# A change to a kernel

A Trainium2 kernel in raw Bass. Each change is traced through the code before it is run; then its result is given, and at the end why.

## The inputs

From the reference program:

~~~python
D_MODEL = 1024
BATCH = 1
SEQ = 2048
DEPTH = 1
POOL_WIDTH = 256
POOL_GROUPS = 4
POOL_WINDOWS = (2, 4, 8, 16)
POOL_GROUP_DIM = POOL_WIDTH // POOL_GROUPS
HGRN_HEADS = 4
HGRN_DK = 64
HGRN_DV = 64
HGRN_WIDTH = HGRN_HEADS * HGRN_DV
HGRN_CHUNK = 64
MIN_F = 1e-20
CONV_WIDTH = 256
CONV_K = 3
DIFF_HEADS = 4
DIFF_DH = 64
DIFF_WIDTH = DIFF_HEADS * 2 * DIFF_DH
Q_BLOCK = 128
N_BRANCH = 4
EPS = 1e-6
NEG = -1e30
IN_SPLITS = (
    POOL_WIDTH, POOL_WIDTH,
    HGRN_HEADS * HGRN_DK, HGRN_HEADS * HGRN_DK, HGRN_WIDTH, HGRN_WIDTH,
    CONV_WIDTH, CONV_WIDTH, CONV_WIDTH, CONV_WIDTH,
    DIFF_WIDTH, DIFF_WIDTH, DIFF_WIDTH, DIFF_WIDTH,
    N_BRANCH * D_MODEL,
)
D_IN = sum(IN_SPLITS)
IN_OFFSETS = tuple(int(v) for v in np.cumsum(IN_SPLITS)[:-1])
kernel_name = "hybrid_pool_hgrn2_conv_diffattn_block"
_drawn_inputs = setup_inputs
def setup_inputs(seed: int = 0) -> dict:
    key = jax.random.key(seed)
    ks = jax.random.split(key, 20)
    def nrm(k, shape, s):
        return jax.random.normal(k, shape, jnp.float32) * s
    D = D_MODEL
    return {
        "x": nrm(ks[0], (BATCH, SEQ, D), 1.0),
        "c": nrm(ks[1], (BATCH, D), 1.0),
        "w_ada": nrm(ks[2], (DEPTH, D, 3 * D), 0.5 * D ** -0.5),
        "b_ada": nrm(ks[3], (DEPTH, 3 * D), 0.02),
        "g_pre": 1.0 + nrm(ks[4], (DEPTH, D), 0.1),
        "g_post": 1.0 + nrm(ks[5], (DEPTH, D), 0.1),
        "w_in": nrm(ks[6], (DEPTH, D, D_IN), D ** -0.5),
        "pool_w": nrm(ks[7], (DEPTH, POOL_GROUPS, POOL_GROUP_DIM, POOL_GROUP_DIM), POOL_GROUP_DIM ** -0.5),
        "pool_scale": 1.0 + nrm(ks[8], (DEPTH, POOL_WIDTH), 0.1),
        "hgrn_lb": nrm(ks[9], (DEPTH, HGRN_HEADS * HGRN_DK), 1.0),
        "hgrn_norm": 1.0 + nrm(ks[10], (DEPTH, HGRN_DV), 0.1),
        "conv_w": nrm(ks[11], (DEPTH, CONV_K, CONV_WIDTH), CONV_K ** -0.5),
        "diff_lam": nrm(ks[12], (DEPTH, 4, DIFF_DH), 0.1),
        "diff_norm": 1.0 + nrm(ks[13], (DEPTH, 2 * DIFF_DH), 0.1),
        "w_merge_pool": nrm(ks[14], (DEPTH, POOL_WIDTH, D), POOL_WIDTH ** -0.5),
        "w_merge_hgrn": nrm(ks[15], (DEPTH, HGRN_WIDTH, D), HGRN_WIDTH ** -0.5),
        "w_merge_conv": nrm(ks[16], (DEPTH, CONV_WIDTH, D), CONV_WIDTH ** -0.5),
        "w_merge_diff": nrm(ks[17], (DEPTH, DIFF_WIDTH, D), DIFF_WIDTH ** -0.5),
        "w_out": nrm(ks[18], (DEPTH, D, D), D ** -0.5),
    }
def setup_inputs(seed=0):
    import zlib
    import numpy as np
    out = dict(_drawn_inputs(seed))
    spreads = {}
    factors = {'pool_scale': 4.326, 'hgrn_norm': 3.684, 'diff_lam': 8.0, 'diff_norm': 4.211}
    for name, (base, spread) in spreads.items():
        noise = np.random.default_rng([zlib.crc32(name.encode()), seed]).standard_normal(out[name].shape)
        drawn = base * np.exp(spread * noise) if base else spread * noise
        out[name] = __import__('jax').numpy.asarray(drawn.astype(out[name].dtype))
    for name, factor in factors.items():
        out[name] = (out[name] * factor).astype(out[name].dtype)
    return out
~~~

## The kernel

This version passes the check below. Parts that the changes do not touch are left out, as marked.

~~~python
import numpy as np
import concourse.bass as bass
from concourse import mybir
from contextlib import ExitStack
F32 = mybir.dt.float32
F32R = mybir.dt.float32r
U8 = mybir.dt.uint8
ACT = mybir.ActivationFunctionType
ALU = mybir.AluOpType
AX = mybir.AxisListType
P = 128
D = 1024
T = 2048
KD = D // P
KH = KD // 2
TG = 512
# ... lines 17 to 34 left out
TH = T // HALVES
PAIR_COLS = (24, 20, 28, 30, 32, 34, 26, 22) + (4, 6, 8, 0, 2, 10, 12, 14, 16, 18) + tuple(range(36, 68, 2))
NU = len(PAIR_COLS)
UNITS = HALVES * NU
PER = 7
PRODUCTS = PER * UNITS
KEPT = PER * NU
SLOTS = PRODUCTS + 10
LEAD, RING = 3, 4
LOW_BY_VECTOR, LOW_BY_POOL = (0, 2, 3, 6), (1, 4, 5)
# ... lines 45 to 53 stand in the diff
BEGIN = ((39, 2), (279, 1))
MIX_BASE = [130 + 12 * i for i in range(8)] + [372 + 25 * i // 2 for i in range(8)]
def column(u):
    return PAIR_COLS[u % NU]
def kind(u):
    col = column(u)
    if col >= MIX_TILES or col < LOCAL_TILES:
        return "plain"
    return {20: "q", 24: "k", 28: "v", 32: "gate"}[col - col % 4]
def where(u, b):
    return column(u) + b // 2, TH * (u // NU) + TG * (b in (1, 2))
class Counts:
    def __init__(self):
        self.o_free, self.hb_free, self.index = {}, {}, {}
        self.low_index, self.turn_index = {}, {}
        o, hb, last = [0] * 4, [0] * 2, [None] * 4
        self.o_total, self.hb_total, self.low_total = {}, {}, {}
        p = low = turned = 0
        for u in range(UNITS):
            for b in OUT_SLOT:
                self.o_free[u, b] = last[b]
                what = kind(u)
                if what != "plain":
                    self.index[u, b] = p
                    self.hb_free[p] = hb[p % 2], low
                if what in ("plain", "gate", "k", "q"):
                    o[b] += 16
                    last[b] = ("stored", o[b])
# ... lines 82 to 86 left out
                if what == "v":
                    self.turn_index[u, b] = turned
                    turned += 1
                    last[b] = ("turned", turned)
# ... lines 91 to 99 left out
def trunk(nc, x, c, w_ada, b_ada, g_pre, g_post, w_in, consts, diff_lam, diff_norm, hgrn_lb, hgrn_norm, conv_w, pool_w, pool_scale,
          hT, wS, post_d, qB, kT, vT, gS, pT, gT, yT, w_merge, wmP):
    with ExitStack() as ctx:
        def sem(name):
            return ctx.enter_context(nc.semaphore(name))
        def tensors(stack, tag):
            return lambda name, shape, dt=F32: stack.enter_context(nc.sbuf_tensor(tag + name, shape, dt))
        def banks(stack, tag):
            return lambda name, shape: stack.enter_context(nc.psum_tensor(tag + name, shape, F32))
        sb = tensors(ctx, "")
        h_hi, h_lo = [sb("h_hi0", [P, KH, TG], F32R)], [sb("h_lo0", [P, KH, TG], F32R)]
        with ExitStack() as zero:
            ada = [zero.enter_context(nc.sbuf_tensor(f"A_ada{k}", [P, 2 * D], F32)) for k in range(KD)]
        h_hi += [sb(f"h_hi{j}", [P, KH, TG], F32R) for j in range(1, PER)]
        h_lo += [sb(f"h_lo{j}", [P, KH, TG], F32R) for j in range(1, PER)]
        w1 = sb("w1", [P, KH, 2 * P])
        w2 = [sb(f"w2_{j}", [P, KH, 2 * P]) for j in range(2)]
        s2, s3 = sb("s2", [P, KH, P]), sb("s3", [P, KH, P])
        w_both = [sb(f"w_both{j}", [P, 2, KH, P], F32R) for j in range(RING)]
# ... lines 119 to 121 left out
        ident = sb("ident", [P, P])
        S = sb("S", [P, 2, P])
# ... lines 124 to 126 left out
        norm_h = sb("norm_h", [P, 1])
        lb = sb("lb", [P, 2])
        omlb = sb("omlb", [P, 2])
        conv_c = sb("conv_c", [P, 3, 2])
        pool_sc = sb("pool_sc", [P, 2])
        inv_count = sb("inv_count", [P, 2])
        gb = [ctx.enter_context(nc.psum_tensor(f"gb{j}", [P, TG], F32)) for j in range(2)]
        with ExitStack() as first:
            sb, ps = tensors(first, "A_"), banks(first, "A_")
            x_all = sb("x_all", [P, 8, D])
# ... lines 137 to 143 stand in the diff
            lam_in, lam_p = sb("lam_in", [P, 4, DH]), sb("lam_p", [P, 2, DH])
            lam_s = sb("lam_s", [P, 2])
            lb_x, lb_e = sb("lb_x", [P, 2]), sb("lb_e", [P, 2])
            all_ones, ones = sb("all_ones", [P, P]), sb("ones", [P, 1])
# ... lines 148 to 153 stand in the diff
            h12, h22, t2 = two(0), two(2), two(4)
            operand = (h11, h21, t2, h11, h12, h22, h21)
            row_in, row = ada_acc[:, 0:D], ada_acc[:, D:2 * D]
            rows = [x_all[:, 6 + t, :] for t in range(2)]
        with ExitStack() as second:
            sb, ps = tensors(second, "C_"), banks(second, "C_")
            PROBS = 6
            prob = [sb(f"prob{j}", [P, 2, TG]) for j in range(PROBS)]
            at = [sb(f"at{j}", [P, 4, P]) for j in range(2)]
            ks = sb("ks", [P, 2, T], F32R)
            v_tok = sb("v_tok", [P, NT, P])
            QT = 3
# ... lines 166 to 181 left out
        with ExitStack() as third:
# ... lines 183 to 193 left out
            X, QX = sb("X", [P, 2, NL, P]), sb("QX", [P, 2, NL, P])
# ... lines 195 to 221 left out
        dchain, achain, pchain = sem("dchain"), sem("achain"), sem("pchain")
# ... lines 223 to 234 left out
        sig_ready, sag_sig, sigc_ready, sigg_ready = (sem("B_" + n) for n in ("sig_ready", "sag_sig", "sigc_ready", "sigg_ready"))
        clipped, logged, scanned, decayed = (sem("B_" + n) for n in ("clipped", "logged", "scanned", "decayed"))
        q_ready, eb_ready, kt_ready, qe_ready = (sem("B_" + n) for n in ("q_ready", "eb_ready", "kt_ready", "qe_ready"))
        spread, xready, prep0, prep1 = (sem("B_" + n) for n in ("spread", "x_ready", "prep0", "prep1"))
        t_done, r_done, o_done, n_done = (sem("B_" + n) for n in ("t_done", "r_done", "o_done", "n_done"))
        tok_ready, picked, state_done, osq_ready = (sem("B_" + n) for n in ("tok_ready", "picked", "state_done", "osq_ready"))
        root_ready, fin_done, pooled, sag_ready = (sem("B_" + n) for n in ("root_ready", "fin_done", "pooled", "sag_ready"))
        yp_ready, yc_ready = sem("B_yp_ready"), sem("B_yc_ready")
        yh_stored, yp_stored, yc_stored = sem("B_yh_stored"), sem("B_yp_stored"), sem("B_yc_stored")
        start = []
# ... lines 245 to 253 stand in the diff
        turned, h_by_v, h_by_a = sem_a("turned"), sem_a("h_by_vector"), sem_a("h_by_scalar")
        t1_made, t2_made, t3_made, t4_made = (sem_a(n) for n in ("t1_made", "t2_made", "t3_made", "t4_made"))
        h11_stored, h21_stored, h_stored = sem_a("h11_stored"), sem_a("h21_stored"), sem_a("h_stored")
        lam_summed, lam_exp, lam_done, lb_sub, lb_exp = (sem_a(n) for n in ("lam_summed", "lam_exp", "lam_done", "lb_sub", "lb_exp"))
        row_loaded, row_used = sem_a("row_loaded"), sem_a("row_used")
        rows_in, row_summed, post_ready, post_stored = (sem_a(n) for n in ("rows_in", "row_summed", "post_ready", "post_stored"))
        def evicted(half, q):
            if q in EVICT_V[half]:
                return h_by_v, half * len(EVICT_V[0]) + EVICT_V[half].index(q) + 1
            return h_by_a, half * len(EVICT_A[0]) + EVICT_A[half].index(q) + 1
# ... lines 264 to 269 left out
        def ada_half(ap, m):
            return ap.rearrange("p (s c) -> p s c", s=2)[:, :, m * TG:(m + 1) * TG]
        def hi_count(half, j, kk):
            return 2 * (PER * half + (j if half else FIRST_ORDER.index(j))) + kk + 1
        def lo_count(half, j, kk):
            if half == 0:
                return h_lo_v, hi_count(0, j, kk)
            if j in LOW_BY_VECTOR:
                return h_lo_v, 2 * (PER + LOW_BY_VECTOR.index(j)) + kk + 1
            return h_lo_p, 2 * LOW_BY_POOL.index(j) + kk + 1
# ... lines 280 to 282 left out
        ada_v = w_ada.rearrange("a (k p) n -> p (a k) n", p=P)
# ... lines 284 to 317 left out
        def mix_step(slot, offset):
            return MIX_BASE.index(slot - offset) if slot - offset in MIX_BASE else None
# ... lines 320 to 325 left out
        def _(sp):
            def load_w1(u):
# ... lines 328 to 330 left out
                sp.dma_start(w1[:, :, :], w_v[:, 0:KH, column(u) * P:(column(u) + 2) * P]).then_inc(w1_loaded, 16)
            def load_w2(u):
                if u >= 2:
                    sp.wait_ge(wlo, PER * (u - 1))
                sp.dma_start(w2[u % 2][:, :, :], w_v[:, KH:KD, column(u) * P:(column(u) + 2) * P]).then_inc(w2_loaded[u % 2], 16)
# ... lines 336 to 345 left out
            def store_split(u, b):
                col, t = where(u, b)
                x = COUNTS.index[u, b] % 2
# ... lines 349 to 358 left out
            def store_v(u, b):
                col, t = where(u, b)
                x = COUNTS.index[u, b] % 2
# ... lines 362 to 370 left out
            def unit_of(half, col):
                return half * NU + PAIR_COLS.index(col - col % 2)
# ... lines 373 to 377 left out
            def load_row(k):
                if k:
                    sp.wait_ge(row_used, k)
                else:
                    sp.wait_ge(mod_summed, 2)
                sp.dma_start(row_in, ada_v[:, k, 2 * D:3 * D]).then_inc(row_loaded, 16)
# ... lines 384 to 390 left out
            def load_k(half, head, g):
                before = loads_of[g].index((half, head))
# ... lines 393 to 396 left out
                for part in range(2):
                    sp.dma_start(ks[DH * part:DH * part + DH, :, g * TG:(g + 1) * TG].bitcast(F32),
                                 kT[head, part, :, g * TG:(g + 1) * TG].rearrange("(m d) t -> d m t", m=2)).then_inc(k_loaded[g], 16)
            def load_v(half, head, g):
                before = loads_of[g].index((half, head))
# ... lines 402 to 512 left out
                if i == 0:
                    sp.dma_start(c_in[:, :, HALO_C:], pT[12:20, :, 0:P].rearrange("n p t -> p n t")).then_inc(c_loaded, 16)
                else:
                    sp.dma_start(c_in[:, :, :], pT[12:20, :, i * P - HALO_C:(i + 1) * P].rearrange("n p t -> p n t")).then_inc(c_loaded, 16)
            def load_gate(i):
                if i % MIX_HALF == 0:
                    stored_through(unit_of(i // MIX_HALF, 10))
                if i >= 2:
                    sp.wait_ge(fin_done, i - 1)
                sp.dma_start(g_in[i % 2][:, :, :], pT[10:12, :, i * P:(i + 1) * P].rearrange("n p t -> p n t")).then_inc(g_loaded[i % 2], 16)
# ... lines 523 to 539 stand in the diff
            for k in range(WHOLE, KD):
                load_ada_half(0, k)
            load_w1(0)
            load_w2(0)
            for k in range(WHOLE, KD):
                load_ada_half(1, k)
            load_w2(1)
            sp.dma_start(lam_in[:, :, :].rearrange("p a d -> p (a d)"),
                         diff_lam.rearrange("a l d -> a (l d)").to_broadcast([P, 4 * DH])).then_inc(consts_in, 16)
            sp.dma_start(norm_d[:, :], diff_norm.rearrange("a p -> p a"), allow_slow_non_contiguous=True).then_inc(consts_in, 16)
            sp.dma_start(lb_x[:, :], hgrn_lb.rearrange("a (n p) -> p (a n)", p=P), allow_slow_non_contiguous=True).then_inc(consts_in, 16)
            for half in range(2):
                sp.dma_start(norm_h[64 * half:64 * half + 64, :], hgrn_norm.rearrange("a p -> p a"), allow_slow_non_contiguous=True).then_inc(consts_in, 16)
            for k in range(3):
                sp.dma_start(conv_c[:, k, :], conv_w[0, k:k + 1, :].rearrange("a (n p) -> p (a n)", p=P),
                             allow_slow_non_contiguous=True).then_inc(consts_in, 16)
            sp.dma_start(pool_sc[:, :], pool_scale.rearrange("a (n p) -> p (a n)", p=P), allow_slow_non_contiguous=True).then_inc(consts_in, 16)
            sp.dma_start(inv_count[:, :], consts["inv_count"]).then_inc(consts_in, 16)
# ... lines 558 to 562 left out
            for n in range(SLOTS):
# ... lines 564 to 580 left out
                if n == PREP + 14:
                    sp.wait_ge(*evicted(1, 3))
                    store_operand(0, 0)
                    store_operand(0, 1)
                if n == PREP + 18:
                    sp.wait_ge(*evicted(1, 7))
# ... lines 587 to 592 left out
                if n == PREP + 26:
                    sp.wait_ge(*evicted(1, 15))
# ... lines 595 to 608 left out
                if n == PREP + 27:
                    sp.wait_ge(turned, 32)
                    sp.dma_start(rows[0], b_ada[:, 2 * D:3 * D].to_broadcast([P, D])).then_inc(rows_in, 16)
                    sp.dma_start(rows[1], g_post.to_broadcast([P, D])).then_inc(rows_in, 16)
# ... lines 613 to 676 left out
        def _(pool):
            tt = nc.gpsimd.tensor_tensor
            chain = [0]
            def link(ins):
                chain[0] += 1
                ins.then_inc(pchain, 1)
                pool.wait_ge(pchain, chain[0])
            def sum_s3_s1(u):
# ... lines 685 to 690 left out
                tt(w1[:, :, P:2 * P], w1[:, :, P:2 * P], w2[u % 2][:, :, P:2 * P], ALU.add).then_inc(s_made, 1)
# ... lines 692 to 698 left out
            def t3(kk):
                pool.wait_ge(*evicted(1, 15))
# ... lines 701 to 717 left out
            def pool_part(i):
# ... lines 719 to 721 left out
                link(tt(sum2[:, :, 1:], a_in[:, :, 1:], a_in[:, :, :-1], ALU.add))
                link(tt(sum4[:, :, 3:], sum2[:, :, 3:], sum2[:, :, 1:-2], ALU.add))
                link(tt(sum8[:, 7:], sum4[:, 1, 7:], sum4[:, 1, 3:-4], ALU.add))
                if i:
                    pool.wait_ge(o_done, i)
                tt(win[64:128, 1, :], sum8[64:128, HALO_P:], sum8[64:128, 8:-8], ALU.add)
# ... lines 728 to 735 left out
            def conv_part(i):
# ... lines 737 to 743 left out
                link(tt(acc[:, :, :], acc[:, :, :], tap[:, :, :], ALU.add))
                link(tt(tap[:, :, :], z_s[:, :, :-2], w[0], ALU.mult))
                link(tt(acc[:, :, :], acc[:, :, :], tap[:, :, :], ALU.add))
# ... lines 747 to 758 left out
            nc.gpsimd.memset(epsb[:, :], EPS).then_inc(ones_set, 1)
            nc.gpsimd.memset(all_ones[:, :], 1.0).then_inc(ones_set, 1)
            nc.gpsimd.memset(ones[:, :], 1.0).then_inc(ones_set, 1)
# ... lines 762 to 796 left out
        def _(act):
            a = nc.scalar.activation
            chain = [0]
            def link(ins):
                chain[0] += 1
                ins.then_inc(achain, 1)
                act.wait_ge(achain, chain[0])
# ... lines 804 to 824 left out
            def copy_out(n):
# ... lines 826 to 832 left out
                a(o[b][:, :], gb[n % 2][:, :], ACT.Copy).then_inc(copied, 1)
# ... lines 834 to 838 left out
            def out_free(u, b):
                stored, low = COUNTS.hb_free[COUNTS.index[u, b]]
                if stored:
                    act.wait_ge(hb_stored[COUNTS.index[u, b] % 2], stored)
                if low:
                    act.wait_ge(out_lo, low)
            def out_high(u, b):
                x = COUNTS.index[u, b] % 2
                output_made(u, b)
                out_free(u, b)
                if kind(u) == "gate":
                    ins = a(hb[x][:, :], o[b][:, :], ACT.Sigmoid)
# ... lines 851 to 853 left out
            def copy_v(u, b):
                x = COUNTS.index[u, b] % 2
# ... lines 856 to 858 left out
            def root_x(half, t):
                y = 8 * half + t
                act.wait_ge(x_in[t], 16 * (half + 1))
                a(square[:, :], xt[t], ACT.Square, accum_out=ss[:, y:y + 1]).then_inc(squared, 1)
                act.wait_ge(squared, y + 1)
                a(rt[:, y:y + 1], ss[:, y:y + 1], ACT.Sqrt, bias=epsb[:, :], scale=1.0 / D).then_inc(rooted, 1)
            def evict(half, q):
                k = q % 8
                act.wait_ge(turned, 16 * half + q + 1)
                if half and q < 8:
                    act.wait_ge(*lo_count(0, PER - 1, 1))
                a(rows_of_h(q), tp[TURN_BANK[half][q]][:, :], ACT.Identity, scale=gs[:, k:k + 1],
# ... lines 871 to 877 stand in the diff
            def high_change(j, kk):
                if kk == 0:
                    act.wait_ge(product_done, PER * (NU - 1) + j + 1)
                act.wait_ge(stage_loaded[(2 * j + kk) % STAGES], 16 * ((2 * j + kk) // STAGES + 1))
                a(parts(h_hi[j], kk), stage[(2 * j + kk) % STAGES], ACT.Copy).then_inc(h_hi_ready, 1)
            def exps(z, m):
                i, p = pieces[z]
                if z >= PROBS:
                    act.wait_ge(t_ready, z - PROBS + 1)
# ... lines 887 to 911 left out
            def gate_sigmoid(i):
# ... lines 913 to 915 left out
                a(sgate[i % 2][:, :, :], g_in[i % 2][:, :, :], ACT.Sigmoid).then_inc(sigg_ready, 1)
            def conv_sigmoid(i):
# ... lines 918 to 920 left out
                a(s_cg[:, :, :], c_in[:, 6:8, HALO_C:], ACT.Sigmoid).then_inc(sigc_ready, 1)
            def sigmoids(i):
# ... lines 923 to 928 left out
                a(f_s[:, :, :], in3[i % 2][:, 2:4, :], ACT.Sigmoid)
                a(k_s[i % 2][:, :, :], in3[i % 2][:, 2:4, :], ACT.Sigmoid, scale=-1.0)
                link(a(q_s[i % 2][:, :, :], in3[i % 2][:, 0:2, :], ACT.Sigmoid))
# ... lines 932 to 937 left out
            def pool_sigmoid(i):
# ... lines 939 to 941 left out
                a(s_ag[i % 2][:, :, :], ag_in[:, :, :], ACT.Sigmoid).then_inc(sag_sig, 1)
# ... lines 943 to 962 left out
                act.wait_ge(n_done, i + 1)
                if i:
                    act.wait_ge(fin_done, i)
                if i < MIX_HALF:
                    act.preload_act_table_set("natural_log_exp_and_others")
                link(a(rs[:, :, :], b7[:, 2:4, :], ACT.Ln, bias=epsb[:, :]))
                a(rs[:, :, :], rs[:, :, :], ACT.Exp, scale=-0.5).then_inc(root_ready, 1)
            def tokens(i):
                act.wait_ge(t_done, i + 1)
# ... lines 972 to 979 stand in the diff
            high(0)
            act.wait_ge(mod_ready, 1)
            for q in list(range(4)) + [8, 9]:
                evict(0, q)
            for kk in range(2):
                high_h(0, kk)
            for n in range(1, LEAD):
                high(n)
# ... lines 988 to 993 stand in the diff
                evict(0, q)
            for kk in range(2):
                high_h(2, kk)
            for n in range(SLOTS):
                u, j = divmod(n, PER)
                if n and n - 1 < PRODUCTS and (n - 1) % PER in COPIED:
                    copy_out(n - 1)
                if n + LEAD < KEPT:
                    high(n + LEAD)
# ... lines 1003 to 1015 left out
                if n == 4:
                    act.wait_ge(consts_in, 16 * 10)
# ... lines 1018 to 1023 left out
                for q in list(range(4, 8)) + list(range(12, 16)):
                    if n == PREP + 10 + q:
                        evict(1, q)
# ... lines 1027 to 1084 left out
        def _(dve):
            tt, ts, stt = nc.vector.tensor_tensor, nc.vector.tensor_scalar, nc.vector.scalar_tensor_tensor
            chain = [0]
            def link(ins):
                chain[0] += 1
                ins.then_inc(dchain, 1)
                dve.wait_ge(dchain, chain[0])
# ... lines 1092 to 1094 left out
            def add_out(n):
# ... lines 1096 to 1101 left out
                tt(o[b][:, :], gb[n % 2][:, :], o[c][:, :], ALU.add).then_inc(summed, 1)
# ... lines 1103 to 1106 left out
            def out_low(u, b):
                x = COUNTS.index[u, b] % 2
# ... lines 1109 to 1113 left out
                else:
                    ins = stt(o[b][:, :].bitcast(F32R), o[b][:, :], QS, hb[x][:, :], ALU.mult, ALU.subtract)
# ... lines 1116 to 1122 left out
            def evict(half, q):
                k = q % 8
                dve.wait_ge(turned, 16 * half + q + 1)
                if half and q < 8:
                    dve.wait_ge(h_hi_ready, 2 * PER)
                ts(rows_of_h(q), tp[TURN_BANK[half][q]][:, :], gs[:, k:k + 1], mod[:, k:k + 1], ALU.mult, ALU.add).then_inc(h_by_v, 1)
            def t1(half, kk):
                dve.wait_ge(*evicted(half, 11))
# ... lines 1131 to 1135 left out
            def t2_(half, kk):
                dve.wait_ge(*evicted(half, 15))
# ... lines 1138 to 1152 left out
            def add_row(k):
                dve.wait_ge(row_loaded, 16 * (k + 1))
                if k == 0:
                    ts(row, row_in, c_act[:, 0:1], None, ALU.mult).then_inc(row_used, 1)
                else:
                    dve.wait_ge(row_used, k)
                    stt(row, row_in, c_act[:, k:k + 1], row, ALU.mult, ALU.add).then_inc(row_used, 1)
            def finish_row():
                dve.wait_ge(row_summed, 1)
                dve.wait_ge(rows_in, 32)
                for half in range(2):
                    cols = slice(half * TG, (half + 1) * TG)
                    link(tt(row[:, cols], tp[half][:, :], rows[0][:, cols], ALU.add))
                    tt(row[:, cols], row[:, cols], rows[1][:, cols], ALU.mult).then_inc(post_ready, 1)
            def begin_attention(half):
                dve.wait_ge(c_consts, 16 * (half + 1))
                nc.vector.tensor_copy(ident_r[:, :], ident[:, :]).then_inc(c_setup, 1)
# ... lines 1170 to 1182 left out
            def factors(i):
# ... lines 1184 to 1188 left out
                if k > 1:
                    dve.wait_ge(wt_ready, several[i] + 1)
                    link(tt(wsum[:, :, 0:k], wts[:, :, 0:k], sm[:, :, 0:k], ALU.mult))
                    link(nc.vector.tensor_reduce(tot[:, :], wsum[:, :, 0:k], AX.X, ALU.add))
# ... lines 1193 to 1198 left out
            def combine(z):
# ... lines 1200 to 1203 left out
                stt(first_map, first_map, cf[i % 3][:, 0, p:p + 1], prob[z % PROBS][:, 1, 0:width(z)], ALU.mult, ALU.add).then_inc(a_ready, 1)
# ... lines 1205 to 1208 left out
            def gate_out(i):
# ... lines 1210 to 1213 left out
                stt(y_out[:, i % 2, :], ob[i % 2][:, 1, :], norm_d[:, :], silu[i % 2][:, :], ALU.mult, ALU.mult).then_inc(y_ready, 1)
# ... lines 1215 to 1236 left out
            def scan(i):
                dve.wait_ge(logged, i + 1)
                link(tt(f_s[:, :, :], f_ab[:, 0, :, :], f_ab[:, 1, :, :], ALU.add))
# ... lines 1240 to 1242 left out
                link(nc.vector.tensor_tensor_scan(b_s[:, :, :].rearrange("p n t -> p (n t)"), scan_m[:, :],
                                                  f_s[:, :, :].rearrange("p n t -> p (n t)"), 0.0, ALU.mult, ALU.add))
                nc.vector.tensor_copy(f_s[:, 0, 0:1], b_s[:, 0, 0:1]).then_inc(scanned, 1)
            def distances_x(i, t, y0, y1):
# ... lines 1247 to 1258 left out
                stt(flat, flat, -1.0, flat, ALU.mult, ALU.min).then_inc(spread, 1)
# ... lines 1260 to 1292 left out
            def advance_state(i):
# ... lines 1294 to 1298 left out
                for t in range(2):
                    ins = stt(S[:, t, :], S[:, t, :], eb[:, t, P - 1:P], kvm[:, t, :], ALU.mult, ALU.add)
                ins.then_inc(state_done, 1)
            def pool_out(i):
                dve.wait_ge(sag_ready, i + 1)
                dve.wait_ge(osq_ready, i + 1)
                if i:
                    dve.wait_ge(yp_stored, 16 * i)
                for t in range(2):
                    ins = stt(yp[:, t, :], b6[:, 2 + t, :], pool_sc[:, t:t + 1], s_ag[i % 2][:, t, :], ALU.mult, ALU.mult)
                ins.then_inc(yp_ready, 1)
            def finish(i):
                dve.wait_ge(sigg_ready, i + 1)
                link(tt(sgate[i % 2][:, :, :], sgate[i % 2][:, :, :], g_in[i % 2][:, :, :], ALU.mult))
                dve.wait_ge(root_ready, i + 1)
                link(tt(rs[:, :, :], b6[:, 0:2, :], rs[:, :, :], ALU.mult))
# ... lines 1315 to 1322 stand in the diff
                dve.wait_ge(ada_in[k], 16)
                if k == 0:
                    ts(ada_acc[:, :], ada[0][:, :], c_act[:, 0:1], None, ALU.mult).then_inc(ada_used, 1)
# ... lines 1326 to 1341 stand in the diff
                tt(gs[:, rows_m], sc1[:, rows_m], g_col[:, rows_m], ALU.mult).then_inc(mod_ready, 1)
# ... lines 1343 to 1364 stand in the diff
            for kk in range(2):
                t2_(0, kk)
            for kk in range(2):
                low_h(2, kk, 0, operand_part(2, kk))
            for n in range(SLOTS):
                if n and n - 1 < PRODUCTS and (n - 1) % PER in SUMMED:
                    add_out(n - 1)
                taken = [hs for hs in att_slot(n)[:1] if hs[0] == 0]
                for half, s in taken:
                    end_units(half, s)
# ... lines 1375 to 1390 left out
                if n == 4:
                    dve.wait_ge(consts_in, 16 * 10)
                    lv = lam_in[:, :, :].rearrange("p (a b) d -> p a b d", b=2)
                    link(tt(lam_p[:, :, :], lv[:, :, 0, :], lv[:, :, 1, :], ALU.mult))
                    nc.vector.tensor_reduce(lam_s[:, :], lam_p[:, :, :], AX.X, ALU.add).then_inc(lam_summed, 1)
                    tt(lb_x[:, :], lb_x[:, :], lb_x[:, :], ALU.subtract).then_inc(lb_sub, 1)
                    link(ts(norm_d[:, :], norm_d[:, :], 1.0 - LAM_INIT, None, ALU.mult))
                if n == 5:
                    dve.wait_ge(lam_exp, 1)
                    link(tt(nlam[:, :], lam_s[:, 1:2], lam_s[:, 0:1], ALU.subtract))
                    link(ts(nlam[:, :], nlam[:, :], -LAM_INIT, None, ALU.add))
# ... lines 1402 to 1405 left out
                    link(ts(omlb[:, :], lb[:, :], -1.0, 1.0, ALU.mult, ALU.add))
                if 0 <= n - PREP - 5 < 8:
                    norm_x(1, n - PREP - 5)
                for q in list(range(4)) + list(range(8, 12)):
                    if n == PREP + 10 + q:
                        evict(1, q)
# ... lines 1412 to 1490 left out
        def _(pe):
            mm = nc.tensor.matmul
            v_turns, turns = [0], [0]
            def bank_free(n):
                if n >= 2:
                    u, j = divmod(n - 2, PER)
                    if j in SUMMED:
                        pe.wait_ge(summed, 3 * u + SUMMED.index(j) + 1)
                    else:
                        pe.wait_ge(copied, 4 * u + COPIED.index(j) + 1)
            def operand_ready(half, j):
                pe.wait_ge(*lo_count(half, j, 1))
            def product(n, part):
# ... lines 1504 to 1512 left out
                to, fresh = gb[n % 2][:, :], j in (0, 1, 3)
                hi, lo = w_hi[n % RING], w_lo[n % RING]
                for k in range(part * KH // 2, (part + 1) * KH // 2):
                    mm(to, hi[:, k, :], h_hi[j][:, k, :], start=(fresh and k == 0), stop=False, skip_group_check=True)
                    mm(to, hi[:, k, :], h_lo[j][:, k, :], start=False, stop=False, skip_group_check=True)
                    last = mm(to, lo[:, k, :], h_hi[j][:, k, :], start=False, stop=(k == KH - 1), skip_group_check=True)
                if part:
                    last.then_inc(product_done, 1)
            def turn_x(half, q):
                g, k = divmod(q, 8)
                pe.wait_ge(xn_ready, 8 * half + 4 * g + 4)
                if last_in_bank(half, q):
                    pe.wait_ge(*evicted(*last_in_bank(half, q)))
# ... lines 1526 to 1537 stand in the diff
                pe.wait_ge(*evicted(1, 15))
                pe.wait_ge(*evicted(1, 11))
                for half in range(2):
                    last = mm(tp[half][:, :], all_ones[:, :], row[:, half * TG:(half + 1) * TG], start=True, stop=True)
                last.then_inc(row_summed, 1)
            def output_made(u, b):
                if b == 3:
                    pe.wait_ge(copied, 4 * u + 4)
                else:
                    pe.wait_ge(summed, 3 * u + {0: 1, 2: 2, 1: 3}[b])
            def turn_v(u, b):
# ... lines 1549 to 1555 left out
                for y in range(4):
                    last = nc.tensor.transpose(vb[:, y, :], o[b][:, y * P:(y + 1) * P], ident[:, :])
                last.then_inc(turned_v, 1)
                v_turns[0] += 1
            def scores(z):
# ... lines 1561 to 1565 left out
                pe.wait_ge(k_loaded[p], 32 * (loads_of[p].index((half, head)) + 1))
                if z == begin[i]:
                    pe.wait_ge(q_loaded[i % QT], 32 * (i // QT + 1))
                for m in range(2):
# ... lines 1570 to 1573 left out
                    mm(bank[:, 0:w], qt[i % QT][:, 0, m, :], ks[:, m, p * TG:p * TG + w], start=True, stop=False)
                    last = mm(bank[:, 0:w], qt[i % QT][:, 1, m, :], ks[:, m, p * TG:p * TG + w], start=False, stop=True)
                    if z == begin[i]:
                        last = mm(bank[:, w - P:w], ident_r[:, :], causal_r[:, :], start=False, stop=True,
                                  skip_group_check=True)
                    last.then_inc(s_ready, 1)
            def turn(z):
                pe.wait_ge(a_ready, z + 1)
                if z in half_begin:
                    pe.wait_ge(copied_v, 8 * (half_begin.index(z) + 1))
                if z:
                    pe.wait_ge(at_ready, z)
                for y in range(width(z) // P):
                    last = nc.tensor.transpose(tb[:, y, :], prob[z % PROBS][:, 0, y * P:(y + 1) * P], ident[:, :])
                last.then_inc(t_ready, 1)
            def values(z):
# ... lines 1590 to 1592 left out
                pe.wait_ge(v_loaded[p], 16 * (loads_of[p].index((half, head)) + 1))
# ... lines 1594 to 1596 left out
                for y in range(nb):
                    last = mm(ob[i % 2][:, 0, :], at[z % 2][:, y, :], v_tok[:, 4 * p + y, :],
                              start=(z == begin[i] and y == 0), stop=(p == 0 and y == nb - 1))
                last.then_inc(pv_done, 1)
            def turn_back(i):
                pe.wait_ge(on_ready, i + 1)
                nc.tensor.transpose(ob[i % 2][:, 1, :], on[:, :], ident[:, :]).then_inc(ot_ready, 1)
# ... lines 1604 to 1620 left out
            def rounds(i, r):
# ... lines 1622 to 1631 left out
                for y in range(4):
                    level = 4 * (r % 2) + y
                    for h in range(2):
                        rows_h = slice(64 * h, 64 * h + 64)
                        if level < NL - 1:
                            last = mm(later_packed(score[r % 2][:, h, y, :], level), X[rows_h, t, level, :],
                                      later(QX[rows_h, t, level, :], level), start=True, stop=True)
                        else:
                            last = mm(score[r % 2][:, h, y, :], k_s[i % 2][rows_h, t, :], q_s[i % 2][rows_h, t, :], start=True, stop=True)
                last.then_inc(r_done, 1)
            def outputs(i):
# ... lines 1643 to 1651 left out
                for t in range(2):
                    mm(b6[:, t, :], S[:, t, :], qe[:, t, :], start=True, stop=False, skip_group_check=True)
                    for h in range(2):
                        mm(b6[64 * h:64 * h + 64, t, :], tok[:, t, 64 * h:64 * h + 64], AT[:, t, h, :], start=False, stop=True,
                           skip_group_check=True)
                for t in range(2):
                    mm(b6[:, 2 + t, :], pool_bd[:, t, :], win[:, t, :], start=True, stop=True, skip_group_check=True)
                for t in range(2):
                    last = mm(b7[:, t, :], tok[:, 2 + t, :], tok[:, t, :], start=True, stop=True)
                last.then_inc(o_done, 1)
            def norms(i):
                pe.wait_ge(osq_ready, i + 1)
                pe.wait_ge(state_done, i + 1)
                mm(b7[:, 2:4, :], mean_w[:, :], osq[:, :, :], start=True, stop=True).then_inc(n_done, 1)
            def transposes(i):
                pe.wait_ge(kt_ready, i + 1)
                if i:
                    pe.wait_ge(fin_done, i)
                    pe.wait_ge(yp_ready, i)
                for t in range(2):
# ... lines 1672 to 1678 stand in the diff
            for q in range(6, 12):
                turn_x(0, q)
            modulate(1)
            for n in range(SLOTS):
                for part in range(2):
                    if n < PRODUCTS:
                        product(n, part)
                    if (n, part) in att_at:
                        attention_ahead(*att_at[n, part])
                    if (n, part) in att_behind:
# ... lines 1689 to 1713 left out
def merge_and_output(nc, x, wmP, w_out, gT, yT, post_d, out):
    with ExitStack() as ctx:
        def sb(name, shape, dt=F32):
            return ctx.enter_context(nc.sbuf_tensor("D_" + name, shape, dt))
        def sem(name):
            return ctx.enter_context(nc.semaphore("D_" + name))
        GB = 4
        wo_stage = sb("wo_stage", [P, D])
        wo_hi = sb("wo_hi", [P, KD, D], F32R)
        wo_lo = sb("wo_lo", [P, KD, D], F32R)
# ... lines 1724 to 1732 left out
        x_in = sb("x_in", [P, D])
        post = sb("post", [P, D])
        o_buf = [sb(f"o_buf{j}", [P, D]) for j in range(2)]
# ... lines 1736 to 1741 left out
        pb = [ctx.enter_context(nc.psum_tensor(f"D_pb{j}", [P, D], F32)) for j in range(2)]
# ... lines 1743 to 1762 left out
        def _(sp):
# ... lines 1764 to 1790 left out
            def body(g, first, last):
# ... lines 1792 to 1795 left out
                for d in range(KD):
                    n = KD * g + d
                    if not (last and d + 2 >= KD):
# ... lines 1799 to 1807 left out
                for b in range(TB):
                    sp.wait_ge(out_ready, TB * g + b)
                    sp.dma_start(x_in[:, :], x[0, bass.ds(rows[b], P), :]).then_inc(x_loaded, 16)
                    if b == 0 and not last:
# ... lines 1812 to 1831 left out
        def _(pool):
            tt = nc.gpsimd.tensor_tensor
            def body(g, first, last):
                for d in range(KD):
# ... lines 1836 to 1838 left out
                    tt(s[:, 0:2, :], s[:, 0:2, :], s[:, 2:4, :], ALU.add).then_inc(paired, 1)
                    pool.wait_ge(paired, n + 1)
                    tt(s[:, 0, :], s[:, 0, :], s[:, 1, :], ALU.add).then_inc(added, 1)
# ... lines 1842 to 1844 left out
                for b in range(TB):
# ... lines 1846 to 1848 left out
                    tt(o_buf[b % 2][:, :], o_buf[b % 2][:, :], x_in[:, :], ALU.add).then_inc(out_ready, 1)
            groups(pool, body)
        @block.vector
        def _(dve):
            tt, stt = nc.vector.tensor_tensor, nc.vector.scalar_tensor_tensor
# ... lines 1854 to 1864 left out
            def body(g, first, last):
# ... lines 1866 to 1876 left out
                if not last:
# ... lines 1878 to 1880 left out
                for b in range(TB):
                    if not last:
# ... lines 1883 to 1891 left out
                    stt(o_buf[b % 2][:, :], pb[b % 2][:, :], rstd[:, :], post[:, :], ALU.mult, ALU.mult).then_inc(scaled, 1)
# ... lines 1893 to 1899 left out
        def _(act):
# ... lines 1901 to 1918 left out
            def sigmoids(g, n, d):
                act.wait_ge(g_loaded[d % GB], 16 * (KD // GB * g + d // GB + 1))
                a(gate[d % GB][:, :, :], gate[d % GB][:, :, :], ACT.Sigmoid).then_inc(g_ready, 1)
# ... lines 1922 to 1926 left out
            def body(g, first, last):
# ... lines 1928 to 1937 left out
                if not last:
# ... lines 1939 to 1942 left out
                for b in range(TB):
                    if not last:
# ... lines 1945 to 1955 left out
                    a(ss[:, :], ss[:, :], ACT.Ln, bias=epsb[:, :], scale=1.0 / D).then_inc(logged, 1)
                    act.wait_ge(logged, n + 1)
                    a(rstd[:, :], ss[:, :], ACT.Exp, scale=-0.5).then_inc(rstd_ready, 1)
                if not last:
# ... lines 1960 to 1970 left out
        def _(pe):
            mm = nc.tensor.matmul
            def output(g, b, half, k):
                tok = slice(b * P, (b + 1) * P)
                cols = slice(half * TG, (half + 1) * TG)
                mm(pb[b % 2][:, cols], m_hi[:, k, tok], wo_hi[:, k, cols], start=(k == 0), stop=False)
                mm(pb[b % 2][:, cols], m_hi[:, k, tok], wo_lo[:, k, cols], start=False, stop=False)
                return mm(pb[b % 2][:, cols], m_lo[:, k, tok], wo_hi[:, k, cols], start=False, stop=(k == KD - 1))
            def body(g, first, last):
                for d in range(KD):
                    n = KD * g + d
                    pe.wait_ge(wm_lo_ready, n + 1)
                    for b, (c0, c1) in enumerate(BRANCH_CHUNKS):
# ... lines 1984 to 1987 left out
                        for k in range(c0, c1):
                            mm(mb[b][:, :], wm_hi[d % 2][:, k, :], y_hi[:, k, :], start=(k == c0), stop=False)
                            mm(mb[b][:, :], wm_hi[d % 2][:, k, :], y_lo[:, k, :], start=False, stop=False)
                            done = mm(mb[b][:, :], wm_lo[d % 2][:, k, :], y_hi[:, k, :], start=False, stop=(k == c1 - 1))
# ... lines 1992 to 2017 left out
def constants():
# ... lines 2019 to 2025 left out
    scan = np.ones((P, 2, P), np.float32)
# ... lines 2027 to 2029 left out
    return {
        "causal": np.where(i[None, :] <= i[:, None], 0.0, NEG).astype(np.float32),
        "ident": np.eye(P, dtype=np.float32),
# ... lines 2033 to 2039 left out
def hybrid_trunk(nc, A, consts, out):
# ... lines 2041 to 2047 left out
    wS = nc.dram_tensor("wS_scratch", [KEPT, P, 2 * KH * P], F32).ap()
    hT = nc.dram_tensor("hT_scratch", [PER, P, KH * TG], F32).ap()
    wmP = nc.dram_tensor("wm_scratch", [KD, P, YC, P], F32).ap()
    post_d = nc.dram_tensor("post_scratch", [P, D], F32).ap()
    w_merge = [A[f"w_merge_{b}"] for b in ("pool", "hgrn", "conv", "diff")]
    trunk(nc, A["x"], A["c"], A["w_ada"], A["b_ada"], A["g_pre"], A["g_post"], A["w_in"], consts, A["diff_lam"], A["diff_norm"],
          A["hgrn_lb"], A["hgrn_norm"], A["conv_w"], A["pool_w"], A["pool_scale"], hT, wS, post_d, qB, kT, vT, gS, pT, gT, yT, w_merge, wmP)
    merge_and_output(nc, A["x"], wmP, A["w_out"], gT, yT, post_d, out)
NAMES = ["x", "c", "w_ada", "b_ada", "g_pre", "g_post", "w_in", "pool_w", "pool_scale", "hgrn_lb", "hgrn_norm", "conv_w",
         "diff_lam", "diff_norm", "w_merge_pool", "w_merge_hgrn", "w_merge_conv", "w_merge_diff", "w_out"]
def kernel(**inputs):
# ... lines 2059 to 2068 left out
    out = nc.dram_tensor("out_dram", (1, T, D), F32, kind="ExternalOutput").ap()
# ... lines 2070 to 2072 left out
~~~

## The check

Each version is built for the chip and then run in the instruction-level simulator with its race detector on. The run must end, and the outputs must be finite and agree with the reference within bounds. A version can fail by a data race, a semaphore race, a deadlock, NaN or inf, wrong values, a read of memory that it has not written, or a refusal by the build. The simulator fills memory that was never written with NaN and refuses most reads of bytes that still belong to an earlier tile.

## Change 1, to the kernel above

~~~diff
--- before.py
+++ after.py
@@ -45,9 +45,9 @@
 FIRST_ORDER = (0, 1, 2, 3, 5, 4, 6)
 TURN_BANK = ((0, 1, 2, 3, 4, 5, 0, 1, 2, 3, 2, 3, 4, 0, 1, 2), tuple(q % 5 for q in range(16)))
 WHOLE = 4
-ADA_GROUPS = (((4, 5), (6, 7)), ((4, 5, 6), (7,)))
-EVICT_V = ((4, 5, 6, 7), (0, 1, 2, 3, 8, 9, 10, 11))
-EVICT_A = ((0, 1, 2, 3, 8, 9, 10, 11, 12, 13, 14, 15), (4, 5, 6, 7, 12, 13, 14, 15))
+COLS = 64
+EVICT_V = ((4, 5), (0, 1, 2, 3, 8, 9, 10, 11))
+EVICT_A = ((0, 1, 2, 3, 8, 9, 10, 11, 6, 7, 12, 13, 14, 15), (4, 5, 6, 7, 12, 13, 14, 15))
 OUT_SLOT = {0: 3, 2: 6, 1: 7, 3: 8}
 COPIED, SUMMED = (0, 2, 3, 6), (1, 4, 5)
 ATTENTION = ((50, 60), (284, 71))
@@ -137,7 +137,8 @@
             ada_acc = sb("ada_acc", [P, 2 * D])
             h11, h21 = sb("h11", [P, KH, TG]), sb("h21", [P, KH, TG])
             square = sb("square", [P, D])
-            c_col, c_sig, c_act = sb("c_col", [P, KD]), sb("c_sig", [P, KD]), sb("c_act", [P, KD])
+            col_rows = sb("col_rows", [4 * KD, P])
+            c_sig, c_act = sb("c_sig", [P, KD]), sb("c_act", [P, KD])
             g_col, b_col = sb("g_col", [P, KD]), sb("b_col", [P, 2 * KD])
             mod, sc1, gs = sb("mod", [P, 2 * KD]), sb("sc1", [P, KD]), sb("gs", [P, KD])
             ss, rt, rstd_x = sb("ss", [P, NT]), sb("rt", [P, NT]), sb("rstd", [P, NT])
@@ -148,6 +149,7 @@
             tp = [ps(f"tp{j}", [P, TG]) for j in range(5)]
             vb = ps("vb", [P, KH, P])
             tp.append(vb[:, :, :].rearrange("p k t -> p (k t)"))
+            turned_cols = gb[1][:, COLS:COLS + 4 * KD]
             xt = [x_all[:, t, :] for t in range(8)]
             quarter = lambda ap: ap.rearrange("p (k t) -> p k t", t=TG)
             two = lambda a: quarter(x_all[:, a:a + 2, :].rearrange("p a n -> p (a n)"))
@@ -245,9 +247,10 @@
         def sem_a(name):
             start.append(sem("A_" + name))
             return start[-1]
-        first_in, cols_in, consts_in = sem_a("first_in"), sem_a("cols_in"), sem_a("consts_in")
+        first_in, cols_turned, consts_in = sem_a("first_in"), sem_a("cols_turned"), sem_a("consts_in")
         ones_set, c_ready = sem_a("ones_set"), sem_a("c_ready")
-        ada_in, ada_used, mod_summed = [sem_a(f"ada_in{j}") for j in range(KD)], sem_a("ada_used"), sem_a("mod_summed")
+        ada_in, ada_used, mod_summed = [sem_a(f"ada_in{j}") for j in range(WHOLE)], sem_a("ada_used"), sem_a("mod_summed")
+        ada_half_in = [[sem_a(f"ada_half_in{m}_{y}") for y in range((KD - WHOLE) // 2)] for m in range(2)]
         mod_ready = sem_a("mod_ready")
         x_in = [sem_a(f"x_in{t}") for t in range(8)]
         squared, rooted, inverted, xn_ready = (sem_a(n) for n in ("squared", "rooted", "inverted", "xn_ready"))
@@ -523,17 +526,16 @@
             def store_y(i, chunk, src, ready, done):
                 sp.wait_ge(ready, i + 1)
                 sp.dma_start(yT[i // 4, :, chunk:chunk + 2, i % 4 * P:(i % 4 + 1) * P], src[:, :, :]).then_inc(done, 16)
-            sp.dma_start(c_col[:, :], c.rearrange("a (k p) -> p (a k)", p=P), allow_slow_non_contiguous=True).then_inc(first_in, 16)
+            sp.dma_start(col_rows[0:KD, :], c.rearrange("a (k p) -> (a k) p", p=P)).then_inc(first_in, 16)
+            sp.dma_start(col_rows[KD:3 * KD, :], b_ada[:, 0:2 * D].rearrange("a (k p) -> (a k) p", p=P)).then_inc(first_in, 16)
+            sp.dma_start(col_rows[3 * KD:4 * KD, :], g_pre.rearrange("a (k p) -> (a k) p", p=P)).then_inc(first_in, 16)
             sp.dma_start(ident[:, :], consts["ident"]).then_inc(first_in, 16)
             for t in range(4):
                 load_x(0, t)
-            sp.dma_start(b_col[:, :], b_ada[:, 0:2 * D].rearrange("a (k p) -> p (a k)", p=P), allow_slow_non_contiguous=True).then_inc(cols_in, 16)
-            sp.dma_start(g_col[:, :], g_pre.rearrange("a (k p) -> p (a k)", p=P), allow_slow_non_contiguous=True).then_inc(cols_in, 16)
             def load_ada(k):
                 sp.dma_start(ada[k][:, :], ada_v[:, k, 0:2 * D]).then_inc(ada_in[k], 16)
             def load_ada_half(m, k):
-                group = [k in ks for ks in ADA_GROUPS[m]].index(True)
-                sp.dma_start(ada_half(ada[k], m), ada_half(ada_v[:, k, 0:2 * D], m)).then_inc(ada_in[WHOLE + 2 * m + group], 16)
+                sp.dma_start(ada_half(ada[k], m), ada_half(ada_v[:, k, 0:2 * D], m)).then_inc(ada_half_in[m][(k - WHOLE) // 2], 16)
             for k in range(WHOLE):
                 load_ada(k)
                 load_x(0, 4 + k)
@@ -871,7 +873,7 @@
                   bias=mod[:, k:k + 1]).then_inc(h_by_a, 1)
             def high_h(j, kk):
                 if j in (0, 1, 5):
-                    act.wait_ge(*evicted(0, {0: 3, 1: 7, 5: 15}[j]))
+                    act.wait_ge(*evicted(0, {0: (1, 3), 1: (5, 7), 5: (13, 15)}[j][kk]))
                 else:
                     act.wait_ge({2: t2_made, 3: t1_made, 4: t3_made, 6: t4_made}[j], kk + 1)
                 a(parts(h_hi[j], kk), operand_part(j, kk), ACT.Copy).then_inc(h_hi_ready, 1)
@@ -972,8 +974,8 @@
                 if i:
                     act.wait_ge(o_done, i)
                 a(tok[:, :, :], b6[:, :, :], ACT.Copy).then_inc(tok_ready, 1)
-            act.wait_ge(first_in, 32)
-            a(c_sig[:, :], c_col[:, :], ACT.Sigmoid).then_inc(c_ready, 1)
+            act.wait_ge(cols_turned, 1)
+            a(c_sig[:, :], turned_cols[:, 0:KD], ACT.Sigmoid).then_inc(c_ready, 1)
             act.wait_ge(ones_set, 3)
             for t in range(8):
                 root_x(0, t)
@@ -988,6 +990,8 @@
             for q in (10, 11):
                 evict(0, q)
             act.wait_ge(mod_ready, 2)
+            for q in (6, 7):
+                evict(0, q)
             for kk in range(2):
                 high_h(1, kk)
             for q in range(12, 16):
@@ -1315,8 +1319,11 @@
                 if i:
                     dve.wait_ge(yh_stored, 16 * i)
                 stt(yh[:, :, :], rs[:, :, :], norm_h[:, :], sgate[i % 2][:, :, :], ALU.mult, ALU.mult).then_inc(fin_done, 1)
+            dve.wait_ge(cols_turned, 1)
+            nc.vector.tensor_copy(b_col[:, :], turned_cols[:, KD:3 * KD])
+            link(nc.vector.tensor_copy(g_col[:, :], turned_cols[:, 3 * KD:4 * KD]))
             dve.wait_ge(c_ready, 1)
-            link(tt(c_act[:, :], c_col[:, :], c_sig[:, :], ALU.mult))
+            link(tt(c_act[:, :], turned_cols[:, 0:KD], c_sig[:, :], ALU.mult))
             for t in range(4):
                 norm_x(0, t)
             def add_ada(k):
@@ -1326,16 +1333,9 @@
                 else:
                     dve.wait_ge(ada_used, k)
                     stt(ada_acc[:, :], ada[k][:, :], c_act[:, k:k + 1], ada_acc[:, :], ALU.mult, ALU.add).then_inc(ada_used, 1)
-            def add_ada_half(m, k):
-                group = [k in ks for ks in ADA_GROUPS[m]].index(True)
-                if k == ADA_GROUPS[m][group][0]:
-                    dve.wait_ge(ada_in[WHOLE + 2 * m + group], 16 * len(ADA_GROUPS[m][group]))
-                dve.wait_ge(ada_used, k + m * (KD - WHOLE))
-                stt(ada_half(ada_acc, m), ada_half(ada[k], m), c_act[:, k:k + 1], ada_half(ada_acc, m), ALU.mult, ALU.add).then_inc(ada_used, 1)
             def finish_mod(m):
                 pair = lambda ap: ap.rearrange("p (s k) -> p s k", s=2)[:, :, KH * m:KH * m + KH]
                 rows_m = slice(KH * m, KH * m + KH)
-                dve.wait_ge(cols_in, 32)
                 dve.wait_ge(mod_summed, m + 1)
                 link(tt(pair(mod[:, :]), pair(gb[m][:, 0:2 * KD]), pair(b_col[:, :]), ALU.add))
                 link(ts(sc1[:, rows_m], mod[:, KD + KH * m:KD + KH * m + KH], 1.0, None, ALU.add))
@@ -1343,22 +1343,17 @@
             for k in range(WHOLE):
                 add_ada(k)
                 norm_x(0, 4 + k)
-            for k in range(WHOLE, KD):
-                add_ada_half(0, k)
             low(0)
             finish_mod(0)
-            for k in range(WHOLE, KD - 1):
-                add_ada_half(1, k)
             for kk in range(2):
                 low_h(0, kk, 0, operand_part(0, kk))
-            add_ada_half(1, KD - 1)
             for n in range(1, LEAD):
                 low(n)
             for kk in range(2):
                 t1(0, kk)
             finish_mod(1)
             dve.wait_ge(mod_ready, 2)
-            for q in range(4, 8):
+            for q in (4, 5):
                 evict(0, q)
             for kk in range(2):
                 low_h(1, kk, 0, operand_part(1, kk))
@@ -1526,12 +1521,21 @@
                 for y in range(4):
                     last = nc.tensor.transpose(tp[TURN_BANK[half][q]][:, y * P:(y + 1) * P], xt[4 * g + y][:, k * P:(k + 1) * P], ident[:, :])
                 last.then_inc(turned, 1)
+            def turn_columns():
+                nc.tensor.transpose(turned_cols, col_rows[:, :], ident[0:4 * KD, 0:4 * KD]).then_inc(cols_turned, 1)
             def modulate(m):
-                pe.wait_ge(ada_used, KD + m * (KD - WHOLE))
-                pe.wait_ge(ones_set, 3)
-                for s in range(2):
-                    for y in range(KD * s + KH * m, KD * s + KH * m + KH):
-                        last = mm(gb[m][:, y:y + 1], ada_acc[:, y * P:(y + 1) * P], ones[:, :], start=True, stop=True)
+                columns = [KD * s + KH * m + y for s in range(2) for y in range(KH)]
+                pe.wait_ge(ada_used, WHOLE)
+                if m == 0:
+                    pe.wait_ge(ones_set, 3)
+                for y in columns:
+                    mm(gb[m][:, y:y + 1], ada_acc[:, y * P:(y + 1) * P], ones[:, :], start=(y == columns[0]), stop=False, skip_group_check=True)
+                for k in range(WHOLE, KD):
+                    if (k - WHOLE) % 2 == 0:
+                        pe.wait_ge(ada_half_in[m][(k - WHOLE) // 2], 32)
+                    for y in columns:
+                        last = mm(gb[m][:, y:y + 1], ada[k][:, y * P:(y + 1) * P], c_act[:, k:k + 1], start=False, stop=(k == KD - 1),
+                                  skip_group_check=True)
                 last.then_inc(mod_summed, 1)
             def sum_row():
                 pe.wait_ge(row_used, KD)
@@ -1672,7 +1676,8 @@
                     nc.tensor.transpose(b6[:, t, :], in3[i % 2][:, 4 + t, :], ident[:, :])
                     last = nc.tensor.transpose(b6[:, 2 + t, :], kt[:, t, :], ident[:, :])
                 last.then_inc(t_done, 1)
-            pe.wait_ge(first_in, 32)
+            pe.wait_ge(first_in, 64)
+            turn_columns()
             for q in range(6):
                 turn_x(0, q)
             modulate(0)
~~~

### Trace

1. Hunks in order.
- Constants: `ADA_GROUPS` goes, `COLS = 64` comes; q 6, 7 of half 0 move from `EVICT_V` to `EVICT_A`.
- SBUF: `c_col` goes, `col_rows` [32, 128] comes.
- `turned_cols = gb[1][:, 64:96]`, a PSUM view.
- Semaphores: `cols_in` replaced by `cols_turned`; `ada_in` cut to 4; four `ada_half_in`.
- SP: three row loads into `col_rows` on `first_in`; half loads signal `ada_half_in[m][(k - 4) // 2]`.
- ACT `high_h`: the wait depends on `kk`.
- ACT: the sigmoid waits `cols_turned` and reads `turned_cols[:, 0:8]`.
- ACT: `evict(0, 6)`, `evict(0, 7)` added.
- DVE: waits `cols_turned`, copies `b_col` and `g_col` out of `turned_cols`; `c_act` reads `turned_cols`.
- DVE: `add_ada_half` and the `cols_in` wait removed.
- DVE: the `add_ada_half` calls removed; it evicts only q 4, 5.
- PE: `turn_columns`; `modulate` accumulates k = 4..7 in `gb[m]`.
- PE: waits `first_in` 64, then `turn_columns()`.

2. `first_in`: four DMAs give 4 × 16 = 64, and PE waits for 64, the full count. Rows 0:8, 8:24 and 24:32 of `col_rows` are all written. ACT's old `first_in` wait is gone, but it now waits on `cols_turned`, which follows the full count. `b_col` and `g_col` now have DVE as writer, ahead of `finish_mod`, with a `link` after the second copy. No unwritten read here.

3. Shapes of `turn_columns`: input [32, 128], identity [32, 32], output [128, 32] fp32 in PSUM columns 64:96 of a 512-column bank. `turned_cols[:, KD:3 * KD]` is 16 columns for `b_col` [128, 16]; `turned_cols[:, 3 * KD:4 * KD]` is 8 for `g_col`. `tt(c_act, turned_cols[:, 0:KD], c_sig, ...)` has one PSUM input, which is the most VectorE may take. The operands are legal. The semaphore count is unchanged: `cols_in` for `cols_turned`, 8 `ada_in` for 4 + 4.

4. Who touches bank `gb[1]` right after the transpose? `gb[1]` is [128, 512] fp32, 2048 bytes per partition, exactly one bank.
- PE: `transpose(turned_cols, ...).then_inc(cols_turned, 1)`.
- ACT: `act.wait_ge(cols_turned, 1)`, then `a(c_sig[:, :], turned_cols[:, 0:KD], ACT.Sigmoid).then_inc(c_ready, 1)`, reading columns 64:72 on 128 partitions.
- DVE: `dve.wait_ge(cols_turned, 1)`, then `tensor_copy(b_col[:, :], turned_cols[:, KD:3 * KD])` on columns 72:88 and `tensor_copy(g_col[:, :], ...)` on columns 88:96, 128 partitions each.

Is the ACT read ordered with the two DVE reads? DVE's `dve.wait_ge(c_ready, 1)` stands after both copies, so they do not wait for the sigmoid. The `link` increments `dchain`, and the printed ACT lines wait only on `cols_turned` before the sigmoid. In both hunks the wait and the read are adjacent, so no omitted line lies between them. One increment releases both engines, and these are the first reads each makes after it.

The Trainium skill, "PSUM — Partial Sum Buffer", states that two different engines on one bank and quadrant at once raise a collision error, that a ScalarE read against a VectorE read counts, and that disjoint columns of the bank do not help. All four quadrants are shared here. This is a PSUM bank conflict that nothing orders, at the very start of the kernel.

5. The third DVE read, `tt(c_act, turned_cols[:, 0:KD], ...)`, follows `wait_ge(c_ready, 1)`, so it comes after the sigmoid has completed. That access is ordered.

6. PE writes to `gb[1]` in `modulate(1)` against those reads. `pe.wait_ge(ada_used, WHOLE)` needs four `add_ada` increments. DVE issues them after the `link` on `c_act`, which followed `c_ready`. All reads of `turned_cols` are therefore complete, and `c_act`, now read by PE, is written. This one closes on the `ada_used` wait.

7. Accumulation in `modulate`. For m = 0, `columns` is 0..3 and 8..11; for m = 1 it is 4..7 and 12..15. Only the first matmul has `start`. By the same skill page, that clears the written-bits of the whole bank on the quadrants it writes, here all four, so the other seven columns overwrite on first touch and the k = 4..7 matmuls add. Each computes `ada[k][:, y*128:(y+1)*128].T @ c_act[:, k]`, the same sum over partitions that the removed `stt` plus ones-matmul gave. Interleaved transposes go to other banks. For m = 0 the columns read of `ada[k]` are 0:512 and 1024:1536, and `ada_half(.., 0)` views [2, 1024] sliced 0:512, which matches; m = 1 gives 512:1024 and 1536:2048, matching too. Values hold.

8. `ada_half_in[m][y]`: k = 4, 5 signal y = 0 and k = 6, 7 signal y = 1, two DMAs each. PE waits for 32 at k = 4 and k = 6, the full count, so no partial count can meet these waits.

9. `evicted` counts for half 0. ACT order: 0..3 and 8, 9 give `h_by_a` 1..6; 10, 11 give 7, 8; 6, 7 give 9, 10; 12..15 give 11..14, matching the new `EVICT_A[0]`. Half 1 starts at `len(EVICT_A[0])` = 14, so `evict(1, 4)` gives 15. DVE: 4, 5 give 1, 2, and half 1 starts at 3. In `high_h(1, 0)` the wait is `evicted(0, 5)` = (`h_by_v`, 2); `high_h(1, 1)` waits (`h_by_a`, 10). `parts` and `rows_of_h` are left out, so which rows each `kk` reads is not shown.

10. Deadlock? `TURN_BANK[0]`: q 6 uses bank 0 after q 0, q 7 bank 1 after q 1, q 8 bank 2, q 9 bank 3, q 10 bank 2 after q 8, q 11 bank 3 after q 9. All those evictions need only `mod_ready` 1. ACT's `evict(0, 6)` needs `mod_ready` 2, which needs `modulate(1)`, issued after `turn_x(0, 11)`; no cycle. q 13, 14 reuse banks 0, 1 and wait through `last_in_bank` on (`h_by_a`, 9) and 10, which ACT reaches before `evict(0, 12)`. ACT reads banks 0, 1 while DVE reads `tp[4]` and `vb`, distinct banks.

11. Removed waits. `add_ada_half` took with it the DVE waits on `ada_in` and `ada_used`. The last reader of `ada[4..7]` is now PE in `modulate(1)`, and `ada` shares bytes with `h_hi[1..]` and `h_lo[1..]`. `high_h(1, ..)` and `low_h(1, ..)` follow `mod_ready` 2, which follows `mod_summed` 2. `load_row(0)` waits `mod_summed` 2 before overwriting `ada_acc`. The bodies of `high` and `low` are left out; no finding rests on them.

12. Weighing. Counts, values and wait cycles close. The open fault is step 4: the ACT sigmoid and the two DVE copies read bank `gb[1]` on all quadrants, released by the same `cols_turned` increment, with no edge between them on any schedule. It is met before anything in steps 6 to 11. The forecast is a data race in the form of a PSUM bank conflict; a pass would need the detector to leave read-against-read bank conflicts unreported.

Verdict before the run: it fails with a data race (chance of passing: 25 in 100).

### Result

The version failed with a data race.

~~~text
PsumBankConflict: PSUM bank conflict (core 0): Activation READ(gb1) and the earlier DVE READ(gb1) both use PSUM bank 1, partitions 0-31, and nothing orders them: the earlier instruction is DVE instruction #2 and engine Activation is only synchronized with DVE instructions through #0.
Prior Instruction I-9965 : DVE TensorCopy out=[dt.float32@A_g_col_set:[[8, 128], [1, 8]]] in=[dt.float32@gb1_set+88:[[512, 128], [1, 8]]]  update:S[dchain]++1
Current Instruction I-4578 : ACT Activation wait:S[A_cols_turned]>=1 out=[dt.float32@A_c_sig_set:[[8, 128], [1, 8]]] in=[dt.float32@gb1_set+64:[[512, 128], [1, 8]], 0, 1, 0] func=ActivationFunctionType.Sigmoid  update:S[A_c_ready]++1
~~~

## Trying a fix

Step 4 already found it: the earlier READ(gb1) is DVE instruction #2, the `g_col` copy at `gb1_set+88`; the current one is the Activation Sigmoid at `gb1_set+64`. Both follow `A_cols_turned`. The repair must order ACT's read against both copies; the existing `c_ready` wait, placed before them, supplies that edge.

~~~diff
--- before.py
+++ after.py
@@ -1321,7 +1321,7 @@
                 stt(yh[:, :, :], rs[:, :, :], norm_h[:, :], sgate[i % 2][:, :, :], ALU.mult, ALU.mult).then_inc(fin_done, 1)
             dve.wait_ge(cols_turned, 1)
+            dve.wait_ge(c_ready, 1)
             nc.vector.tensor_copy(b_col[:, :], turned_cols[:, KD:3 * KD])
             link(nc.vector.tensor_copy(g_col[:, :], turned_cols[:, 3 * KD:4 * KD]))
-            dve.wait_ge(c_ready, 1)
             link(tt(c_act[:, :], turned_cols[:, 0:KD], c_sig[:, :], ALU.mult))
             for t in range(4):
~~~

The sigmoid increments `c_ready` on completion, so all three DVE reads of `turned_cols` now follow it. The sigmoid waits only on `cols_turned`, which needs no DVE work, so no cycle arises, and no count or space total changes. `modulate(1)` still reaches these reads through `ada_used`. The remaining risk is a second fault behind the first, in the reuse of `ada` by `h_hi` and `h_lo` or in left-out bodies; a pass is likely. Chance of passing: 85 in 100.

The patched version passed the check.

The run confirms that this order satisfies the check; the patched version was not run on a chip. The patch cures the fault and keeps the whole change. It gives up the overlap of the sigmoid with the two copies, and the kept `dve.wait_ge(cols_turned, 1)` is now redundant, since `c_ready` follows the transpose. Making the sigmoid wait for the copies' `link` on `dchain` would be another place to mend.

## Why change 1 failed

The deciding rule is that two engines may not use one PSUM bank and quadrant without an order between them, even when both only read and their columns are disjoint. The Trainium skill, "PSUM — Partial Sum Buffer", states it. Before the change DMAs loaded `c_col`, `b_col` and `g_col` into SBUF, where the rule does not apply.

A chip would be harmed too when the reads overlap: that page reports mostly wrong read data besides the error; not run on a chip.

The trace in hindsight. The forecast was right, and step 4 decided it. It named the two readers, their shared release and the late `c_ready` wait.

The result settles the doubt of step 12: the detector does report a bank conflict between two reads. Step 9 left open which rows each `kk` reads, step 11 the bodies of `high` and `low`, and step 10 rested on the unprinted body of `last_in_bank`. The patched version keeps those lines unchanged and passed, so the check finds no fault there. The trace named no second fault, and none showed.

To carry over. When a change lets two engines use one PSUM bank and quadrant, reading or writing, check that semaphores order one access after the other. A shared wait on the producer does not order two readers, and disjoint columns within one bank and quadrant do not help.
